# A change to a kernel

A Trainium2 kernel in raw Bass. Each change is traced through the code before it is run; then its result is given, and at the end why.

## The inputs

From the reference program:

~~~python
D_MODEL = 1024
BATCH = 1
SEQ = 128
DEPTH = 1
DEC_BATCH = 1
DEC_SEQ = 128
PAST_LEN = 128
GRID_W = 64
D_S5 = 768
S5_H = 16
N_S5_GROUPS = D_S5 // S5_H
S5_STATE = 64
D_FNET = D_MODEL - D_S5
N_FNET_GROUPS = 4
FNET_GW = D_FNET // N_FNET_GROUPS
N_EXPERTS = 32
TOP_K = 4
D_FF = D_MODEL
SWIGLU_LIMIT = 7.0
SWIGLU_ALPHA = 1.702
RMS_EPS = 1e-6
DT_MIN = 1e-3
DT_MAX = 1e-1
POS_TEMP = 10000.0
kernel_name = 'hymba_s5_fnet_moe_diffusion_step'
_drawn_inputs = setup_inputs
def setup_inputs(seed: int = 0) -> dict:
    key = jax.random.key(seed)
    ks = jax.random.split(key, 32)
    f32 = jnp.float32
    def nrm(k, shape, scale):
        return scale * jax.random.normal(k, shape, f32)
    G, P, H, E, D = N_S5_GROUPS, S5_STATE, S5_H, N_EXPERTS, D_MODEL
    lam_im = jnp.broadcast_to(jnp.pi * jnp.arange(P, dtype=f32), (DEPTH, 2, G, P)) + nrm(ks[7], (DEPTH, 2, G, P), 0.01)
    return {
        'x_prompt': nrm(ks[0], (BATCH, SEQ, D), 1.0),
        'x_sample': nrm(ks[1], (DEC_BATCH, DEC_SEQ, D), 1.0),
        'c': nrm(ks[2], (DEC_BATCH, D), 1.0),
        'state_s5_re': nrm(ks[3], (DEC_BATCH, DEPTH, 2, G, P), 0.3),
        'state_s5_im': nrm(ks[4], (DEC_BATCH, DEPTH, 2, G, P), 0.3),
        'c_ctx': nrm(ks[5], (D,), 1.0),
        'w_ada': nrm(ks[6], (DEPTH, D, 6 * D), D ** -0.5),
        'b_ada': nrm(ks[8], (DEPTH, 6 * D), 0.01),
        'norm1_g': 1.0 + nrm(ks[9], (DEPTH, D), 0.02),
        'w_in': nrm(ks[10], (DEPTH, D, D), D ** -0.5),
        's5_lam_re': -0.5 + nrm(ks[11], (DEPTH, 2, G, P), 0.01),
        's5_lam_im': lam_im,
        's5_log_dt': jax.random.uniform(ks[12], (DEPTH, 2, G), f32, math.log(DT_MIN), math.log(DT_MAX)),
        's5_b_re': nrm(ks[13], (DEPTH, 2, G, P, H), (2 * H) ** -0.5),
        's5_b_im': nrm(ks[14], (DEPTH, 2, G, P, H), (2 * H) ** -0.5),
        's5_c_re': nrm(ks[15], (DEPTH, 2, G, H, P), (2 * P) ** -0.5),
        's5_c_im': nrm(ks[16], (DEPTH, 2, G, H, P), (2 * P) ** -0.5),
        's5_d': nrm(ks[17], (DEPTH, D_S5), 1.0),
        's5_w_glu': nrm(ks[18], (DEPTH, D_S5, D_S5), D_S5 ** -0.5),
        'w_fnet': nrm(ks[19], (DEPTH, N_FNET_GROUPS, FNET_GW, FNET_GW), FNET_GW ** -0.5),
        'w_out': nrm(ks[20], (DEPTH, D, D), D ** -0.5),
        'norm2_g': 1.0 + nrm(ks[21], (DEPTH, D), 0.02),
        'w_router': nrm(ks[22], (DEPTH, D, E), D ** -0.5),
        'b_router': nrm(ks[23], (DEPTH, E), 0.01),
        'w_gate': nrm(ks[24], (DEPTH, E, D, D_FF), D ** -0.5),
        'b_gate': nrm(ks[25], (DEPTH, E, D_FF), 0.01),
        'w_up': nrm(ks[26], (DEPTH, E, D, D_FF), D ** -0.5),
        'b_up': nrm(ks[27], (DEPTH, E, D_FF), 0.01),
        'w_down': nrm(ks[28], (DEPTH, E, D_FF, D), D_FF ** -0.5),
        'b_down': nrm(ks[29], (DEPTH, E, D), 0.01),
        'norm_f_g': 1.0 + nrm(ks[30], (D,), 0.02),
    }
def setup_inputs(seed=0):
    import zlib
    import numpy as np
    out = dict(_drawn_inputs(seed))
    spreads = {}
    factors = {'s5_lam_re': 3.835,
     'b_router': 3.139,
     'b_gate': 8.0,
     'b_up': 8.0,
     'b_down': 8.0,
     'norm_f_g': 2.764}
    for name, (base, spread) in spreads.items():
        noise = np.random.default_rng([zlib.crc32(name.encode()), seed]).standard_normal(out[name].shape)
        drawn = base * np.exp(spread * noise) if base else spread * noise
        out[name] = __import__('jax').numpy.asarray(drawn.astype(out[name].dtype))
    for name, factor in factors.items():
        out[name] = (out[name] * factor).astype(out[name].dtype)
    return out
~~~

## The kernel

This version passes the check below. Parts that the changes do not touch are left out, as marked.

~~~python
import math
from contextlib import ExitStack
import numpy as np
import concourse.bass as bass
from concourse import mybir
F32 = mybir.dt.float32
BF16 = mybir.dt.bfloat16
I32 = mybir.dt.int32
ALU = mybir.AluOpType
ACT = mybir.ActivationFunctionType
AX = mybir.AxisListType
P = 128
D = 1024
L = 128
KD = D // P
CH = 4
NC = L // CH
G = 48
NP = G // 2
HS = 16
ST = 64
DS5 = G * HS
NCT = DS5 // P
TC = 2 * NC
NE = 32
SL_ = 64
NR = NE + 4 * 2 * L // SL_
NRT = NR + 1
HALF = 512
MODW = 256
SPLIT = 8
EPS = 1e-6
TWO_PI = 2.0 * math.pi
C1 = 6.28125
C2 = float(np.float32(np.round((TWO_PI - C1) * 2.0 ** 20) / 2.0 ** 20))
C3 = TWO_PI - C1 - C2
ROUND_MAGIC = 1.5 * 2.0 ** 23
NSLOT = 8
K_ROWS = KD
def pair_slot(e, m):
    return (3 * e + m) % (NSLOT // 2)
_C = {}
# ... lines 43 to 47 left out
CW = _w
def constant_tile():
    t = np.zeros((P, CW), np.float32)
    def put(name, a):
        t[:a.shape[0], _C[name][0]:_C[name][0] + a.shape[1]] = a
# ... lines 53 to 62 left out
    tt = CH * (r % NC) + r // NC
# ... lines 64 to 70 left out
    put("iota", np.tile(np.arange(256.0), (P, 1)))
    put("eye", np.tile(np.eye(NE), (4, 1)))
    return t
def position_table():
    t = np.arange(L)
    q = D // 4
    omega = (np.float32(1.0) / np.float32(10000.0) ** (np.arange(q, dtype=np.float32) / np.float32(q))).astype(np.float32)
    def emb(p):
        a = p.astype(np.float32)[:, None] * omega[None]
        return np.concatenate([np.sin(a), np.cos(a)], -1)
    return np.concatenate([emb(t // 64), emb(t % 64)], -1).astype(np.float32)
def build(nc, cst_d, pos_d, x_prompt, x_sample, c_lat, st_re, st_im, c_ctx, w_ada, b_ada, norm1_g, w_in,
# ... lines 83 to 86 left out
    with ctx:
        BASE = 16512
        SLOT = 4 * D * 4
        RING = BASE
        E_OFF = RING + 3 * SLOT
        W_OFF = RING + 6 * SLOT
        R_OFF = W_OFF + 8 * D * 4
        top = [0]
        def at(name, off, shape, dt=F32):
            n = int(np.prod(shape[1:])) * (2 if dt == BF16 else 4)
            top[0] = max(top[0], off + n)
            return nc.alloc_sbuf_tensor_at(name, shape, dt, offset=off)
# ... lines 99 to 102 left out
        U = at("U", E_OFF + 30720, [P, G, TC])
        DU = at("DU", E_OFF + 30720 + 12288, [P, NP, TC])
# ... lines 105 to 110 left out
        SL = at("SL", W_OFF, [P, 2, 2, NC + 1, G])
# ... lines 112 to 114 left out
        GT = at("GT", R_OFF, [P, G, P])
# ... lines 116 to 119 left out
        h2 = at("h2", R_OFF, [P, 2, D])
        bdn = at("bdn", R_OFF + 8192, [NE, D])
        braw = at("braw", R_OFF + 12288, [96, 2, D])
        MISC = R_OFF + 20480
        T_OFF = R_OFF + 24576
        T = at("T", T_OFF, [P, NP, CH * HS])
        bias3 = at("bias3", T_OFF, [96, 2, D], BF16)
        wrt = at("wrt", T_OFF + 4096, [P, KD, NE])
        G_OFF = T_OFF + 6144
        tmpg = at("tmpg", G_OFF, [P, CH, HS, NP])
        KK = at("KK", G_OFF, [P, 6, 7 * HS])
        tmpc = at("tmpc", G_OFF + 6144, [P, 5, HS, NP])
        SM = G_OFF + 6144 + 7680
        wglu = at("wglu", G_OFF, [P, NCT, DS5])
        X_OFF = G_OFF + 18432
        x_tok = at("x_tok", X_OFF, [P, 2, D])
        mod = at("mod", X_OFF + 8192, [P, 6 * MODW])
        HT_OFF = X_OFF + 8192 + 6144
        hT = at("hT", HT_OFF, [P, KD, 256])
        ycT = at("ycT", HT_OFF, [P, KD, 256])
        CO = HT_OFF + 8192
        cst = at("cst", CO, [P, CW])
# ... lines 142 to 153 left out
        sqj = at("sqj", R_OFF + 12288, [P, D])
        otmp = at("otmp", R_OFF + 10240, [P, HALF])
        g2s = at("g2s", HT_OFF, [P, D])
        gfs = at("gfs", HT_OFF + 4096, [P, D])
        assert top[0] <= 229344, top[0]
        def C(name, rows=slice(None)):
            a, b = _C[name]
            return cst[rows, a:b]
        PT = at("PT", SM, [P, 288])
        natL = at("natL", T_OFF, [96, P])
        natS = at("natS", T_OFF + 512, [96, P])
        natT = at("natT", T_OFF + 1024, [G, 2, ST])
        natD = at("natD", T_OFF + 1536, [NP, 2, CH, HS])
        natCc = at("natCc", T_OFF + 2048, [16, P])
        rawT = at("rawT", T_OFF + 2560, [G, 2])
        rawD = at("rawD", T_OFF + 2592, [NP, 2, HS])
        Ap = at("Ap", SM + 1152, [P, 2, 5, G])
        Fp = at("Fp", SM + 1152 + 1920, [P, 2, CH, G])
        sc = at("sc", T_OFF + 2752, [P, 16, G])
        cT = at("cT", T_OFF + 2752 + 3072, [P, 16])
        Xs = at("Xs", G_OFF, [P, HALF])
        XT = at("XT", G_OFF + 2048, [P, 4, P])
        gcl = at("gcl", G_OFF + 4096, [P, HALF])
        sgm = at("sgm", G_OFF + 6144, [P, HALF])
        upc = at("upc", G_OFF + 8192, [P, HALF])
        acts = at("acts", G_OFF + 10240, [P, HALF])
        actT = at("actT", G_OFF + 12288, [P, 4, P])
        ys = at("ys", G_OFF + 14336, [P, HALF])
        sel = at("sel", G_OFF + 16384, [P, 2, SL_])
        selw = at("selw", G_OFF + 16384 + 512, [P, 2, 2, SL_])
        selb = at("selb", G_OFF + 16384 + 1536, [96, SL_], BF16)
        selT = at("selT", T_OFF + 5120, [P, 2 * P])
        lg = at("lg", MISC, [P, 2, NE])
        m8 = at("m8", MISC + 256, [P, 2, 8])
        gt = at("gt", MISC + 320, [P, 2, NE])
        eq = [at(f"eq{i}", MISC + 576 + 256 * i, [P, 2, NE]) for i in range(2)]
        ex = at("ex", MISC + 1088, [P, 2, NE])
        rank = at("rank", MISC + 1344, [P, 2, NE])
        comb = at("comb", MISC + 1600, [P, 2, NE])
        r1c = at("r1c", MISC + 1856, [P, 8])
        cnt = at("cnt", MISC + 1888, [NE, 8])
        cmp = at("cmp", MISC + 1920, [NE, 52])
        brt_f = at("brt_f", MISC + 2944, [1, 64])
        tbl = at("tbl", MISC + 2144, [1, 160], I32)
        brt = at("brt", MISC + 2784, [1, NE])
        combT = at("combT", T_OFF + 5120, [NE, 256])
        r1 = at("r1", G_OFF + 4096, [96, 2, D])
        ps = ctx.enter_context(nc.psum_tensor("ps", [P, 8, HALF], F32))
        kd_dram = nc.dram_tensor("k_windows", [G * HS, 7 * HS], F32, kind="Internal").ap()
        S = {}
        def sem(name):
            if name not in S:
                S[name] = ctx.enter_context(nc.semaphore(name))
            return S[name]
        NB = 5
        STAGES = (("params", 1), ("B", 4), ("Cc", 4), ("gt0", 6), ("gt1", 6), ("m12", 1),
# ... lines 210 to 219 left out
        def bank(stage, i=0):
            return ps[:, (first[stage] + i) % NB, :]
        def claim(pe, stage, i=0):
            n = first[stage] + i
            if n >= NB:
                pe.wait_ge(bank_drained[n % NB], n // NB)
            return ps[:, n % NB, :]
        def filled(eng, stage, i=0):
            eng.wait_ge(bank_full, first[stage] + i + 1)
            return ps[:, (first[stage] + i) % NB, :]
        def drained(ins, stage, i=0):
            ins.then_inc(bank_drained[(first[stage] + i) % NB], 1)
        OUT = [[ps[:, 2 * tau + dh, :] for dh in range(2)] for tau in range(2)]
        pG, pU, pX, pT = (ps[:, b, :] for b in (4, 5, 6, 7))
        early = [("ada", 0, 0), ("ada", 0, 1), ("ada", 1, 0), ("ada", 1, 1), ("w_in", 0, 0), ("w_in", 0, 1)]
        early += [("ada", j, b) for j in range(2, 6) for b in range(2)]
        early_id = {u: n + 1 for n, u in enumerate(early)}
        early_in = [sem(f"early_in{i}") for i in range(3)]
        early_used = [sem(f"early_used{i}") for i in range(3)]
        def early_wait(eng, unit):
            n = early_id[unit]
            eng.wait_ge(early_in[n % 3], 16 * (n // 3 + (1 if n % 3 else 2)))
            return ring[n % 3]
        def early_release(ins, unit):
            ins.then_inc(early_used[early_id[unit] % 3], 1)
        def mod_bank(j):
            col = (j % 2) * MODW
            return ps[:, 5 if j == 5 else 5 + j // 2, col:col + MODW]
        block = ctx.enter_context(nc.Block())
        def tok_rows(j, s):
            b = (j % 2) * 64 + s * 32
            return slice(b, b + 32), j // 2
        def store_tokens(eng, j):
            for s, t in ((0, y_prompt), (1, y_sample)):
                rows, tau = tok_rows(j, s)
                eng.dma_start(t[0].rearrange("(c j) d -> j c d", j=CH)[j], h2[rows, tau, :]).then_inc(sem("y_out"), 16)
        W6 = [(w_gate, 0), (w_gate, 1), (w_up, 0), (w_up, 1), (w_down, 0), (w_down, 1)]
        UNITS = ("g0", "g1", "u0", "u1", "d0", "d1")
        unit_in = [sem(f"expert_{u}_in") for u in UNITS]
        unit_used = [sem(f"expert_{u}_used") for u in UNITS]
        def halves(w, e, b):
            return w[0, e].rearrange("(b k p) c -> b p k c", b=2, p=P)[b]
        @block.sync
        def _(sp):
            def load(dst, src, s):
                sp.dma_start(dst, src).then_inc(sem(s), 16)
# ... lines 266 to 310 left out
            def first_expert(i):
                if i < 3:
                    last = max(n for n in early_id.values() if n % 3 == i)
                    sp.wait_ge(early_used[i], last // 3 + 1)
                sp.dma_start(ring[i][:, :, :], halves(W6[i][0], 0, W6[i][1])).then_inc(unit_in[i], 16)
# ... lines 316 to 338 left out
            def refill(e, phase, i, done, done_before):
                sp.wait_ge(unit_in[i], 16 * e)
                if i >= 2:
                    sp.wait_ge(unit_used[i - 2], done)
                else:
                    sp.wait_ge(unit_used[i + 4], done_before)
                w = W6[i][0][0].rearrange("e (b k p) c -> e b p k c", b=2, p=P)
                sp.dma_start(ring[2 * pair_slot(phase, i // 2) + i % 2][:, :, :],
                             w[bass.ds(e, 1), W6[i][1]].rearrange("e p k c -> (e p) k c")).then_inc(unit_in[i], 16)
            def first_round(e):
                return sp.value_load(tbl[0:1, bass.ds(e + 2 * NRT, 1)], min_val=1, max_val=NR)
# ... lines 350 to 367 left out
        def scan(eng, chain, parts):
            count = [0]
            last = [0] * len(parts)
            def put(i, ins):
                count[0] += 1
                ins.then_inc(chain, 1)
                last[i] = count[0]
            def settle(i):
                if last[i]:
                    eng.wait_ge(chain, last[i])
# ... lines 378 to 402 left out
            for i in range(len(parts)):
                settle(i)
        def loc_out(copy, b, kb, r):
            for d in range(2):
                o = SL[:, r, d, 1 - d:1 - d + NC, 8 * kb:8 * kb + 8].rearrange("p c x -> p x c")
                ins = copy(o, b[:, d * 256:(d + 1) * 256].rearrange("p (x c) -> p x c", c=NC))
            return ins
        def twice(b):
            return b.rearrange("p (g h) -> p g h", h=HS).unsqueeze(2).broadcast_to([64, 24, 2, HS])
        def zc_view(i):
            return zc[:, :, P * i:P * (i + 1)].rearrange("p j (g h) -> p g j h", h=HS)
        @block.gpsimd
        def _(pool):
            n = [0]
            def link(ins):
                n[0] += 1
                ins.then_inc(sem("pool_chain"), 1)
                pool.wait_ge(sem("pool_chain"), n[0])
# ... lines 421 to 424 left out
            pool.wait_ge(sem("small_in"), 16 * 8)
            pool.tensor_copy(natT[:, :, :], rawT[:, :].unsqueeze(2).broadcast_to([G, 2, ST])).then_inc(sem("nat_rep"), 1)
            pool.tensor_copy(natD[:, :, :, :], rawD[:, :, :].unsqueeze(2).broadcast_to([NP, 2, CH, HS]))\
                .then_inc(sem("nat_rep"), 1)
# ... lines 429 to 478 left out
            pool.sem_inc(sem("bias_rest"), 1)
            pool.tensor_copy(bias3[32:64, :, :], r1[32:64, :, :]).then_inc(sem("bias_second"), 1)
            pool.wait_ge(sem("bias_third"), 1)
            link(pool.tensor_tensor(r1[64:96, :, :], r1[64:96, :, :], bias3[64:96, :, :], ALU.subtract))
            pool.tensor_copy(bias3[64:96, :, :], r1[64:96, :, :]).then_inc(sem("bias_last"), 1)
            pool.wait_ge(sem("bias_second"), 1)
            pool.wait_ge(sem("bias_last"), 1)
            pool.sem_inc(sem("bias_ready"), 1)
        @block.tensor
        def _(pe):
            ident = C("ident")
            def tr(out, src):
                k = src.shape[0]
                return pe.transpose(out, src, ident[0:k, 0:k])
            def full(ins):
                ins.then_inc(bank_full, 1)
# ... lines 495 to 531 left out
            def gt_tables(d):
                pe.wait_ge(sem("gm_ready"), d + 1)
                g = gm[d][:, :, :, :, :].rearrange("p r j h k -> p (r j h) k")
                for i in range(6):
                    b = claim(pe, f"gt{d}", i)
                    for n in range(4):
                        ins = tr(b[:, n * P:(n + 1) * P], g[:, :, 4 * i + n])
                    full(ins)
            def spread(stage, rows):
                for q in range(4):
                    b = claim(pe, stage, q)
                    full(pe.matmul(b[:, 0:MODW], C("ssel", slice(32 * q, 32 * q + 32)), rows[32 * q:32 * q + 32, :],
                                   start=True, stop=True))
# ... lines 545 to 558 left out
            def turn_tokens(stage, src, ready):
                pe.wait_ge(sem(ready), 8)
                for i in range(4):
                    b = claim(pe, stage, i)
                    for k in range(2):
                        for tau in range(2):
                            ins = tr(b[:, k * 256 + tau * P:k * 256 + (tau + 1) * P],
                                     src[:, tau, (2 * i + k) * P:(2 * i + k + 1) * P])
                    full(ins)
# ... lines 568 to 708 left out
            for tau in range(2):
                for dh in range(2):
                    b = claim(pe, "o", 2 * tau + dh)
                    for k in range(KD):
                        ins = pe.matmul(b, ycT[:, k, tau * P:(tau + 1) * P], wout[:, k, dh * HALF:(dh + 1) * HALF],
                                        start=(k == 0), stop=(k == KD - 1))
                    full(ins)
            spread("gs2", mod[:, 4 * MODW:5 * MODW])
            spread("sh2", mod[:, 3 * MODW:4 * MODW])
            mod_chunk(5)
            turn_tokens("h2T", h2, "h2_ready")
            pe.wait_ge(sem("route_in"), 16 * 3)
            pe.wait_ge(sem("h2T_ready"), 4)
            b = claim(pe, "lg")
            for tau in range(2):
                o = b[:, tau * NE:(tau + 1) * NE]
                pe.matmul(o, C("ones", slice(0, 1)), brt[:, :], start=True, stop=False)
                for k in range(KD):
                    ins = pe.matmul(o, hT[:, k, tau * P:(tau + 1) * P], wrt[:, k, :], start=False, stop=(k == KD - 1))
            full(ins)
            pe.wait_ge(sem("gainf_in"), 32)
            pe.wait_ge(sem("mod_rows"), 6)
            for q in range(4):
                rows = slice(32 * q, 32 * q + 32)
                b = claim(pe, "end", q)
                pe.matmul(b[:, 0:MODW], C("ssel", rows), mod[rows, 5 * MODW:6 * MODW], start=True, stop=True)
                full(pe.matmul(b[:, MODW:2 * MODW], C("ssel", rows), gains[rows, 0, :], start=True, stop=True))
            pe.wait_ge(sem("mask_ready"), 1)
            b = claim(pe, "rk")
            pe.matmul(b[:, 0:NE], C("triu"), gt[:, 0, :], start=True, stop=True)
            pe.matmul(b[:, NE:2 * NE], C("ones"), gt[:, 0, :], start=True, stop=False)
            pe.matmul(b[:, NE:2 * NE], C("triu"), gt[:, 1, :], start=False, stop=True)
            for tau in range(2):
                ins = pe.matmul(b[0:NE, 64:65], gt[:, tau, :], C("ones")[:, 0:1], start=(tau == 0), stop=(tau == 1))
            full(ins)
            pe.wait_ge(sem("rounds_ready"), 1)
            b = claim(pe, "cu")
            full(pe.matmul(b[0:NE, 0:1], C("triu", slice(0, NE))[:, 0:NE], cnt[:, 1:2], start=True, stop=True))
            pe.wait_ge(sem("cmp_ready"), 1)
            b = claim(pe, "tb")
            pe.matmul(b[0:1, 0:NRT], C("ones", slice(0, NE))[:, 0:1], cmp[:, 0:NRT], start=True, stop=True)
            pe.matmul(b[0:1, NRT:2 * NRT], cnt[:, 1:2], cmp[:, 0:NRT], start=True, stop=True)
            pe.matmul(b[0:1, 2 * NRT + NE:2 * NRT + NE + 1], cnt[:, 1:2], C("ones", slice(0, NE))[:, 0:1], start=True, stop=True)
            full(pe.matmul(b[0:1, 2 * NRT:2 * NRT + NE], cnt[:, 1:2], C("triu", slice(0, NE))[:, 0:NE],
                           start=True, stop=True))
            pe.wait_ge(sem("comb_ready"), 1)
            b = claim(pe, "cb")
            for tau in range(2):
                ins = tr(b[0:NE, tau * P:(tau + 1) * P], comb[:, tau, :])
            full(ins)
            pe.wait_ge(sem("tables"), 1)
            total = pe.value_load(tbl[0:1, 2 * NRT + NE:2 * NRT + NE + 1], min_val=NE, max_val=NR)
            def gather(r):
                pe.wait_ge(sem("sel_ready"), r + 1)
                for tau in range(2):
                    for dh in range(2):
                        ins = pe.matmul(pX[64 * dh:64 * dh + 64, :], sel[:, tau, :],
                                        h2[:, tau, dh * HALF:(dh + 1) * HALF], start=(tau == 0), stop=(tau == 1),
                                        skip_group_check=True)
                ins.then_inc(sem("gathered"), 1)
            def turn_x(r):
                pe.wait_ge(sem("Xs_ready"), r + 1)
                for n in range(4):
                    ins = tr(pT[:, n * P:(n + 1) * P], Xs[:, n * P:(n + 1) * P])
                ins.then_inc(sem("X_turned"), 1)
            def scatter(r):
                pe.wait_ge(sem("ys_ready"), r + 2)
                pe.wait_ge(sem("selT_ready"), r + 2)
                for tau in range(2):
                    for dh in range(2):
                        rows = slice(64 * dh, 64 * dh + 64)
                        ins = pe.matmul(OUT[tau][dh], selT[rows, tau * P:(tau + 1) * P], ys[rows, :],
                                        start=False, stop=False, skip_group_check=True)
                ins.then_inc(sem("scattered"), 1)
            def expert_round(R, e, phase):
                def w(i):
                    return ring[2 * pair_slot(phase, i // 2) + i % 2]
                pe.wait_ge(sem("XT_ready"), R + 1)
                pe.wait_ge(sem("selb_ready"), R + 1)
                for m, out in ((0, pG), (1, pU)):
                    if m == 1:
                        pe.wait_ge(sem("selT_ready"), R + 1)
                    for fh in range(2):
                        pe.matmul(out[64 * fh:64 * fh + 64, :], selb[:, :], bias3[:, m, fh * HALF:(fh + 1) * HALF],
                                  start=True, stop=False, skip_group_check=True)
                    for k in range(KD):
                        i = 2 * m + k // 4
                        if k % 4 == 0:
                            pe.wait_ge(unit_in[i], 16 * e + 16)
                        for fh in range(2):
                            ins = pe.matmul(out[64 * fh:64 * fh + 64, :], XT[:, k % 4, (k // 4) * 64:(k // 4) * 64 + 64],
                                            w(i)[:, k % 4, fh * HALF:(fh + 1) * HALF], start=False,
                                            stop=(k == KD - 1), skip_group_check=True)
                        if k % 4 == 3:
                            ins.then_inc(unit_used[i], 1)
                    if m == 0:
                        pe.wait_ge(sem("ys_ready"), R + 1)
                        gather(R + 1)
                scatter(R - 1)
                pe.wait_ge(sem("act_ready"), R + 1)
                for n in range(4):
                    ins = tr(pG[:, n * P:(n + 1) * P], acts[:, n * P:(n + 1) * P])
                ins.then_inc(sem("act_turned"), 1)
                turn_x(R + 1)
                pe.wait_ge(sem("selw_ready"), R + 1)
                for tau in range(2):
                    ins = tr(pU[:, tau * P:(tau + 1) * P], selw[:, tau, :, :].rearrange("p a b -> p (a b)"))
                ins.then_inc(sem("sel_turned"), 1)
                pe.wait_ge(sem("actT_ready"), R + 1)
                for k in range(KD):
                    i = 4 + k // 4
                    if k % 4 == 0:
                        pe.wait_ge(unit_in[i], 16 * e + 16)
                    for dh in range(2):
                        ins = pe.matmul(pX[64 * dh:64 * dh + 64, :], actT[:, k % 4, (k // 4) * 64:(k // 4) * 64 + 64],
                                        w(i)[:, k % 4, dh * HALF:(dh + 1) * HALF], start=(k == 0), stop=(k == KD - 1),
                                        skip_group_check=True)
                    if k % 4 == 3:
                        ins.then_inc(unit_used[i], 1)
            gather(0)
            pe.wait_ge(sem("combT_ready"), 1)
            for bb in range(NB):
                pe.wait_ge(bank_drained[bb], len([n for n in range(njobs) if n % NB == bb]))
            for tau in range(2):
                for dh in range(2):
                    ins = pe.matmul(OUT[tau][dh], combT[:, tau * P:(tau + 1) * P], bdn[:, dh * HALF:(dh + 1) * HALF],
                                    start=True, stop=False, skip_group_check=True)
            ins.then_inc(sem("combT_used"), 1)
            turn_x(0)
            pe.wait_ge(sem("bias_ready"), 1)
            def round_start(e):
                return pe.value_load(tbl[0:1, bass.ds(e + 2 * NRT, 1)], min_val=0, max_val=NR)
            with pe.Fori(0, NE // 4) as quad:
                for phase in range(4):
                    e = 4 * quad + phase
                    with pe.Fori(round_start(e), round_start(e + 1)) as R:
# ... lines 845 to 847 left out
        def _(act):
# ... lines 849 to 855 left out
            for i in range(4):
                b = filled(act, "Cc", i)
                ins = act.copy(Ct[:, 4 * i:4 * i + 4, :], b[:, 0:384].rearrange("p (h x) -> p h x", x=96))
                drained(ins, "Cc", i)
            act.wait_ge(bank_drained[(first["Cc"] + 3) % NB], (first["Cc"] + 3) // NB + 1)
            act.sem_inc(sem("Ct_ready"), 4)
            act.wait_ge(sem("pos_added"), 4)
            for tau in range(2):
                act.activation(h_tok[:, tau, :], x_tok[:, tau, :], ACT.Square, accum_out=ss[:, tau:tau + 1])\
                    .then_inc(sem("ss_ready"), 1)
            for d in range(2):
# ... lines 867 to 869 left out
                for i in range(6):
                    b = filled(act, f"gt{d}", i)
                    k = d * NP + 4 * i
                    drained(act.copy(GT[:, k:k + 4, :], b.rearrange("p (k x) -> p k x", x=P)), f"gt{d}", i)
            act.wait_ge(bank_drained[(first["gt1"] + 5) % NB], (first["gt1"] + 5) // NB + 1)
            act.sem_inc(sem("GT_ready"), 12)
            for i in (1, 3):
                b = filled(act, "hT", i)
                ins = act.copy(hT[:, 2 * i:2 * i + 2, :], b.rearrange("p (k x) -> p k x", x=256))
                drained(ins, "hT", i)
                act.wait_ge(bank_drained[(first["hT"] + i) % NB], (first["hT"] + i) // NB + 1)
                act.sem_inc(sem("hT_ready"), 1)
            def copy_signal(dst, src, stage, i, s):
                drained(act.copy(dst, src), stage, i)
                n = first[stage] + i
                act.wait_ge(bank_drained[n % NB], n // NB + 1)
                act.sem_inc(sem(s), 1)
# ... lines 887 to 943 left out
            for tau in range(2):
                act.wait_ge(sem("x2_ready"), 2 * tau + 2)
                act.activation(sqj[:, :], x_tok[:, tau, :], ACT.Square, accum_out=ss[:, tau:tau + 1])\
                    .then_inc(sem("ss_ready"), 1)
                act.wait_ge(sem("ss_ready"), 3 + tau)
# ... lines 949 to 955 left out
            for q in range(4):
                b = filled(act, "end", q)
                act.copy(g2s[:, q * MODW:(q + 1) * MODW], b[:, 0:MODW]).then_inc(sem("g2_ready"), 1)
                copy_signal(gfs[:, q * MODW:(q + 1) * MODW], b[:, MODW:2 * MODW], "end", q, "gainf_ready")
            act.wait_ge(sem("bias_rest"), 1)
            act.copy(bias3[64:96, :, :], r1[64:96, :, :]).then_inc(sem("bias_third"), 1)
            act.wait_ge(sem("tables"), 1)
            total = act.value_load(tbl[0:1, 2 * NRT + NE:2 * NRT + NE + 1], min_val=NE, max_val=NR)
            def empty_x(r):
                act.wait_ge(sem("gathered"), r + 1)
                act.copy(Xs[:, :], pX).then_inc(sem("Xs_ready"), 1)
            empty_x(0)
            with act.Fori(0, total) as R:
                act.wait_ge(sem("gcl_ready"), R + 1)
                act.activation(sgm[:, :], gcl[:, :], ACT.Sigmoid, scale=1.702).then_inc(sem("sgm_ready"), 1)
                empty_x(R + 1)
                act.wait_ge(sem("sel_turned"), R + 1)
                act.copy(selT[:, :], pU[:, 0:2 * P]).then_inc(sem("selT_ready"), 1)
                act.wait_ge(unit_used[5], R + 1)
                act.copy(ys[:, :], pX).then_inc(sem("ys_ready"), 1)
            for tau in range(2):
                act.wait_ge(sem("x3_ready"), 2 * tau + 2)
                act.activation(sqj[:, :], x_tok[:, tau, :], ACT.Square, accum_out=ss[:, tau:tau + 1])\
                    .then_inc(sem("ss_ready"), 1)
                act.wait_ge(sem("ss_ready"), 5 + tau)
            act.wait_ge(sem("ms_ready"), 3)
            act.activation(ss[:, 4:6], ss[:, 2:4], ACT.Sqrt).then_inc(sem("rms_ready"), 1)
            act.wait_ge(sem("y_ready"), 2)
            for j in (2, 3):
# ... lines 985 to 988 left out
        def _(dve):
            n_ = [0]
            def link(ins):
                n_[0] += 1
                ins.then_inc(sem("dve_chain"), 1)
                dve.wait_ge(sem("dve_chain"), n_[0])
            def tt(o, a, b_, op):
                link(dve.tensor_tensor(o, a, b_, op))
            def copy_signal(dst, src, stage, i, s):
                drained(dve.tensor_copy(dst, src), stage, i)
                n = first[stage] + i
                dve.wait_ge(bank_drained[n % NB], n // NB + 1)
                dve.sem_inc(sem(s), 1)
# ... lines 1002 to 1032 left out
            A = lambda r, m: Ap[:, r, m, :]
            tt(A(0, 1), v(4), v(9), ALU.mult)
            tt(A(1, 1), v(4), v(8), ALU.mult)
            def cmul(ore, oim, ar, ai, br, bi, t):
                tt(ore, ar, br, ALU.mult)
                tt(t, ai, bi, ALU.mult)
                tt(ore, ore, t, ALU.subtract)
                tt(oim, ar, bi, ALU.mult)
                tt(t, ai, br, ALU.mult)
                tt(oim, oim, t, ALU.add)
# ... lines 1043 to 1067 left out
            def bbx_fill(d):
                j0 = CH - 1 if d == 0 else 0
                if d == 0:
                    dve.wait_ge(sem("cleared"), 4)
                else:
                    dve.wait_ge(bank_full, first["gt0"] + 6)
                    link(dve.memset(bbx[1][:, :, :, :, :], 0.0))
                for g2 in range(2):
                    rows = slice(64 * g2, 64 * g2 + 64)
                    for r in range(2):
                        link(dve.tensor_copy(bbx[d][rows, :, r, g2, :].rearrange("p k h -> p h k"), gm[d][rows, r, j0, :, :]))
                dve.sem_inc(sem("bbx_ready"), 1)
# ... lines 1080 to 1087 left out
            def norm_scale(nth):
                dve.wait_ge(sem("ss_ready"), 2 * nth)
                link(dve.tensor_scalar(ss[:, 2:4], ss[:, 0:2], 1.0 / D, EPS, ALU.mult, ALU.add))
                dve.sem_inc(sem("ms_ready"), 1)
                dve.wait_ge(sem("rms_ready"), nth)
                link(dve.reciprocal(ss[:, 6:8], ss[:, 4:6]))
            def mod_rows(j, gain=None):
                dve.wait_ge(sem("mod_filled"), (2, 2, 4, 4, 5, 6)[j])
                m = mod[:, j * MODW:(j + 1) * MODW]
                tt(m, mod_bank(j), m, ALU.add)
                if gain is not None:
                    link(dve.scalar_tensor_tensor(out=m, in0=m, scalar=1.0, in1=gains[:, gain, :], op0=ALU.add, op1=ALU.mult))
                dve.sem_inc(sem("mod_rows"), 1)
# ... lines 1101 to 1241 left out
            link(dve.reciprocal(r1c[:, 6:8], r1c[:, 4:6]))
            tt(comb[:, :, :], ex[:, :, :], wide(r1c[:, 6:8].unsqueeze(2)), ALU.mult)
            dve.sem_inc(sem("comb_ready"), 1)
            b = filled(dve, "rk")
            link(dve.tensor_copy(cnt[:, 0:1], b[0:NE, 64:65]))
            link(dve.scalar_tensor_tensor(out=rank[:, :, :], in0=b[:, 0:2 * NE].rearrange("p (t e) -> p t e", e=NE),
                                          scalar=1.0, in1=gt[:, :, :], op0=ALU.add, op1=ALU.mult))
            dve.sem_inc(bank_drained[first["rk"] % NB], 1)
            link(dve.tensor_scalar(rank[:, :, :], rank[:, :, :], -1.0, None, ALU.add))
            link(dve.tensor_scalar(cnt[:, 1:2], cnt[:, 0:1], float(SL_), 1.0, ALU.is_gt, ALU.add))
            for n in range(2, 2 * L // SL_):
                link(dve.scalar_tensor_tensor(out=cnt[:, 1:2], in0=cnt[:, 0:1], scalar=float(n * SL_), in1=cnt[:, 1:2],
                                              op0=ALU.is_gt, op1=ALU.add))
            dve.sem_inc(sem("rounds_ready"), 1)
            b = filled(dve, "cu")
            tt(cnt[:, 4:5], b[0:NE, 0:1], cnt[:, 1:2], ALU.add)
            dve.sem_inc(bank_drained[first["cu"] % NB], 1)
            link(dve.tensor_scalar(cmp[:, 0:NRT], C("iota", slice(0, NE))[:, 0:NRT], cnt[:, 4:5], None, ALU.is_ge))
            dve.sem_inc(sem("cmp_ready"), 1)
            b = filled(dve, "tb")
            link(dve.tensor_scalar(tbl[:, 0:NRT], b[0:1, 0:NRT], float(NE - 1), None, ALU.min))
            tt(brt_f[:, 0:NRT], C("iota", slice(0, 1))[:, 0:NRT], b[0:1, NRT:2 * NRT], ALU.subtract)
            link(dve.tensor_scalar(tbl[:, NRT:2 * NRT], brt_f[:, 0:NRT], float(SL_), None, ALU.mult))
            link(dve.tensor_copy(tbl[:, 2 * NRT:2 * NRT + 1 + NE], b[0:1, 2 * NRT:2 * NRT + 1 + NE]))
            dve.sem_inc(bank_drained[first["tb"] % NB], 1)
            dve.sem_inc(sem("tables"), 1)
            b = filled(dve, "cb")
            link(dve.tensor_copy(combT[:, :], b[0:NE, 0:256]))
            dve.sem_inc(bank_drained[first["cb"] % NB], 1)
            dve.sem_inc(sem("combT_ready"), 1)
            total = dve.value_load(tbl[0:1, 2 * NRT + NE:2 * NRT + NE + 1], min_val=NE, max_val=NR)
            lo = _C["iota"][0]
            def expert_of(r):
                e = dve.value_load(tbl[0:1, bass.ds(r, 1)], min_val=0, max_val=NE - 1)
                base = dve.value_load(tbl[0:1, bass.ds(r + NRT, 1)], min_val=0, max_val=256 - SL_)
                return e, cst[:, bass.ds(base + lo, SL_)]
            def select(r):
                e, slots = expert_of(r)
                for tau in range(2):
                    ins = dve.tensor_scalar(sel[:, tau, :], slots, rank[:, tau, bass.ds(e, 1)], None, ALU.is_equal)
                ins.then_inc(sem("sel_ready"), 1)
                return e
            def select_weighted(r):
                e, slots = expert_of(r)
                for tau in range(2):
                    for n in range(2):
                        ins = dve.tensor_scalar(selw[:, tau, n, :], slots, rank[:, tau, bass.ds(e, 1)],
                                                comb[:, tau, bass.ds(e, 1)], ALU.is_equal, ALU.mult)
                ins.then_inc(sem("selw_ready"), 1)
            def bias_row(e):
                dve.tensor_copy(selb[:, :], cst[0:96, bass.ds(e + _C["eye"][0], 1)].broadcast_to([96, SL_]))\
                    .then_inc(sem("selb_ready"), 1)
            bias_row(select(0))
            dve.memset(ys[:, :], 0.0).then_inc(sem("ys_ready"), 1)
            dve.wait_ge(sem("combT_used"), 1)
            dve.memset(selT[:, :], 0.0).then_inc(sem("selT_ready"), 1)
            dve.wait_ge(sem("X_turned"), 1)
            dve.tensor_copy(XT[:, :, :], pT.rearrange("p (n x) -> p n x", x=P)).then_inc(sem("XT_ready"), 1)
            with dve.Fori(0, total) as R:
                dve.wait_ge(sem("gathered"), R + 1)
                e1 = select(R + 1)
                select_weighted(R)
                dve.wait_ge(unit_used[1], R + 1)
                dve.tensor_scalar(gcl[:, :], pG, 7.0, None, ALU.min).then_inc(sem("gcl_ready"), 1)
                dve.wait_ge(unit_used[3], R + 1)
                dve.tensor_scalar(upc[:, :], pU, 7.0, -7.0, ALU.min, ALU.max).then_inc(sem("upc_ready"), 1)
                dve.wait_ge(sem("upc_ready"), R + 1)
                dve.wait_ge(sem("gcl_ready"), R + 1)
                dve.scalar_tensor_tensor(out=upc[:, :], in0=upc[:, :], scalar=1.0, in1=gcl[:, :], op0=ALU.add,
                                         op1=ALU.mult).then_inc(sem("glin_ready"), 1)
                bias_row(e1)
                dve.wait_ge(sem("glin_ready"), R + 1)
                dve.wait_ge(sem("sgm_ready"), R + 1)
                dve.tensor_tensor(acts[:, :], upc[:, :], sgm[:, :], ALU.mult).then_inc(sem("act_ready"), 1)
                dve.wait_ge(sem("act_turned"), R + 1)
                dve.tensor_copy(actT[:, :, :], pG.rearrange("p (n x) -> p n x", x=P)).then_inc(sem("actT_ready"), 1)
                dve.wait_ge(sem("X_turned"), R + 2)
                dve.tensor_copy(XT[:, :, :], pT.rearrange("p (n x) -> p n x", x=P)).then_inc(sem("XT_ready"), 1)
                dve.wait_ge(sem("sel_turned"), R + 1)
            dve.wait_ge(sem("scattered"), total + 1)
            dve.wait_ge(sem("g2_ready"), 4)
            for tau in range(2):
                for dh in range(2):
                    tt(Xs[:, :], OUT[tau][dh], g2s[:, dh * HALF:(dh + 1) * HALF], ALU.mult)
                    x = x_tok[:, tau, dh * HALF:(dh + 1) * HALF]
                    tt(x, x, Xs[:, :], ALU.add)
                    dve.sem_inc(sem("x3_ready"), 1)
            norm_scale(3)
            dve.wait_ge(sem("gainf_ready"), 4)
            for tau in range(2):
                link(dve.scalar_tensor_tensor(out=h2[:, tau, :], in0=x_tok[:, tau, :], scalar=ss[:, 6 + tau:7 + tau],
                                              in1=gfs[:, :], op0=ALU.mult, op1=ALU.mult))
                dve.sem_inc(sem("y_ready"), 1)
_INS = ['x_prompt', 'x_sample', 'c', 'state_s5_re', 'state_s5_im', 'c_ctx', 'w_ada', 'b_ada', 'norm1_g', 'w_in',
        's5_lam_re', 's5_lam_im', 's5_log_dt', 's5_b_re', 's5_b_im', 's5_c_re', 's5_c_im', 's5_d', 's5_w_glu',
        'w_fnet', 'w_out', 'norm2_g', 'w_router', 'b_router', 'w_gate', 'b_gate', 'w_up', 'b_up', 'w_down',
        'b_down', 'norm_f_g']
_OUTS = [(1, L, D), (1, L, D), (1, 1, 2, G, ST), (1, 1, 2, G, ST)]
def kernel(**inputs):
    import concourse.bacc as bacc
    from concourse.bass_utils import run_bass_kernel_spmd
    nc = bacc.Bacc("TRN2", target_bir_lowering=False, num_devices=1)
    arrays, args = {}, []
    for name, a in [("constants", constant_tile()), ("positions", position_table())] + \
# ... lines 1346 to 1348 left out
        args.append(nc.dram_tensor(f"in_{name}", a.shape, mybir.dt.from_np(a.dtype), kind="ExternalInput").ap())
    for i, shape in enumerate(_OUTS):
        args.append(nc.dram_tensor(f"out_{i}", shape, F32, kind="ExternalOutput").ap())
# ... lines 1352 to 1355 left out
~~~

## The check

Each version is built for the chip and then run in the instruction-level simulator with its race detector on. The run must end, and the outputs must be finite and agree with the reference within bounds. A version can fail by a data race, a semaphore race, a deadlock, NaN or inf, wrong values, a read of memory that it has not written, or a refusal by the build. The simulator fills memory that was never written with NaN and refuses most reads of bytes that still belong to an earlier tile. The race detector takes semaphore waits and drains, with what follows from them, as order. Queue order serves between TensorE's matmuls and transposes, except in the row-tile case below; on another engine it does not order a compute instruction's write after an earlier compute instruction's read, whatever the distance. It also counts as data races, when nothing orders them, two engines on one PSUM bank and 32-partition quadrant, reads included; two matmuls from different row tiles of one tiling mode into one bank and quadrant; and two Pool instructions in which different Q7 cores both read or both write the same 16 partitions, the cores being counted from each operand's start partition. A wait on an engine's compute instruction covers its earlier compute instructions. Most reads of SBUF or PSUM bytes last written under another tensor's name are refused, padding included.

## Change 1, to the kernel above

~~~diff
--- before.py
+++ after.py
@@ -23,10 +23,11 @@
 NCT = DS5 // P
 TC = 2 * NC
 NE = 32
-SL_ = 64
+SL_ = 32
 NR = NE + 4 * 2 * L // SL_
 NRT = NR + 1
 HALF = 512
+QU = D // 4
 MODW = 256
 SPLIT = 8
 EPS = 1e-6
@@ -171,17 +172,17 @@
         Fp = at("Fp", SM + 1152 + 1920, [P, 2, CH, G])
         sc = at("sc", T_OFF + 2752, [P, 16, G])
         cT = at("cT", T_OFF + 2752 + 3072, [P, 16])
-        Xs = at("Xs", G_OFF, [P, HALF])
-        XT = at("XT", G_OFF + 2048, [P, 4, P])
-        gcl = at("gcl", G_OFF + 4096, [P, HALF])
-        sgm = at("sgm", G_OFF + 6144, [P, HALF])
-        upc = at("upc", G_OFF + 8192, [P, HALF])
-        acts = at("acts", G_OFF + 10240, [P, HALF])
-        actT = at("actT", G_OFF + 12288, [P, 4, P])
-        ys = at("ys", G_OFF + 14336, [P, HALF])
+        Xs = at("Xs", G_OFF, [P, QU])
+        XT = at("XT", G_OFF + 1024, [P, 2, P])
+        gcl = at("gcl", G_OFF + 2048, [P, QU])
+        sgm = at("sgm", G_OFF + 3072, [P, QU])
+        upc = at("upc", G_OFF + 4096, [P, QU])
+        acts = at("acts", G_OFF + 5120, [P, QU])
+        actT = at("actT", G_OFF + 6144, [P, 2, P])
+        ys = at("ys", G_OFF + 14336, [P, QU])
         sel = at("sel", G_OFF + 16384, [P, 2, SL_])
-        selw = at("selw", G_OFF + 16384 + 512, [P, 2, 2, SL_])
-        selb = at("selb", G_OFF + 16384 + 1536, [96, SL_], BF16)
+        selw = at("selw", G_OFF + 16384 + 256, [P, 2, 4, SL_])
+        selb = at("selb", G_OFF + 16384 + 1280, [96, SL_], BF16)
         selT = at("selT", T_OFF + 5120, [P, 2 * P])
         lg = at("lg", MISC, [P, 2, NE])
         m8 = at("m8", MISC + 256, [P, 2, 8])
@@ -192,10 +193,10 @@
         comb = at("comb", MISC + 1600, [P, 2, NE])
         r1c = at("r1c", MISC + 1856, [P, 8])
         cnt = at("cnt", MISC + 1888, [NE, 8])
-        cmp = at("cmp", MISC + 1920, [NE, 52])
-        brt_f = at("brt_f", MISC + 2944, [1, 64])
-        tbl = at("tbl", MISC + 2144, [1, 160], I32)
-        brt = at("brt", MISC + 2784, [1, NE])
+        cmp = at("cmp", MISC + 1920, [NE, 68])
+        brt_f = at("brt_f", MISC + 3008, [1, 68])
+        tbl = at("tbl", MISC + 2208, [1, 168], I32)
+        brt = at("brt", MISC + 2880, [1, NE])
         combT = at("combT", T_OFF + 5120, [NE, 256])
         r1 = at("r1", G_OFF + 4096, [96, 2, D])
         ps = ctx.enter_context(nc.psum_tensor("ps", [P, 8, HALF], F32))
@@ -229,8 +230,9 @@
             return ps[:, (first[stage] + i) % NB, :]
         def drained(ins, stage, i=0):
             ins.then_inc(bank_drained[(first[stage] + i) % NB], 1)
-        OUT = [[ps[:, 2 * tau + dh, :] for dh in range(2)] for tau in range(2)]
-        pG, pU, pX, pT = (ps[:, b, :] for b in (4, 5, 6, 7))
+        OUT = [[ps[:, dq, tau * QU:(tau + 1) * QU] for dq in range(4)] for tau in range(2)]
+        pG, pU, pX, pY = (ps[:, b, 0:QU] for b in (4, 5, 6, 7))
+        pA, pS, pT = (ps[:, b, QU:2 * QU] for b in (4, 5, 6))
         early = [("ada", 0, 0), ("ada", 0, 1), ("ada", 1, 0), ("ada", 1, 1), ("w_in", 0, 0), ("w_in", 0, 1)]
         early += [("ada", j, b) for j in range(2, 6) for b in range(2)]
         early_id = {u: n + 1 for n, u in enumerate(early)}
@@ -761,23 +763,23 @@
             def gather(r):
                 pe.wait_ge(sem("sel_ready"), r + 1)
                 for tau in range(2):
-                    for dh in range(2):
-                        ins = pe.matmul(pX[64 * dh:64 * dh + 64, :], sel[:, tau, :],
-                                        h2[:, tau, dh * HALF:(dh + 1) * HALF], start=(tau == 0), stop=(tau == 1),
+                    for dq in range(4):
+                        ins = pe.matmul(pX[32 * dq:32 * dq + 32, :], sel[:, tau, :],
+                                        h2[:, tau, dq * QU:(dq + 1) * QU], start=(tau == 0), stop=(tau == 1),
                                         skip_group_check=True)
                 ins.then_inc(sem("gathered"), 1)
             def turn_x(r):
                 pe.wait_ge(sem("Xs_ready"), r + 1)
-                for n in range(4):
+                for n in range(2):
                     ins = tr(pT[:, n * P:(n + 1) * P], Xs[:, n * P:(n + 1) * P])
                 ins.then_inc(sem("X_turned"), 1)
             def scatter(r):
                 pe.wait_ge(sem("ys_ready"), r + 2)
                 pe.wait_ge(sem("selT_ready"), r + 2)
                 for tau in range(2):
-                    for dh in range(2):
-                        rows = slice(64 * dh, 64 * dh + 64)
-                        ins = pe.matmul(OUT[tau][dh], selT[rows, tau * P:(tau + 1) * P], ys[rows, :],
+                    for dq in range(4):
+                        rows = slice(32 * dq, 32 * dq + 32)
+                        ins = pe.matmul(OUT[tau][dq], selT[rows, tau * P:(tau + 1) * P], ys[rows, :],
                                         start=False, stop=False, skip_group_check=True)
                 ins.then_inc(sem("scattered"), 1)
             def expert_round(R, e, phase):
@@ -786,42 +788,39 @@
                 pe.wait_ge(sem("XT_ready"), R + 1)
                 pe.wait_ge(sem("selb_ready"), R + 1)
                 for m, out in ((0, pG), (1, pU)):
-                    if m == 1:
-                        pe.wait_ge(sem("selT_ready"), R + 1)
-                    for fh in range(2):
-                        pe.matmul(out[64 * fh:64 * fh + 64, :], selb[:, :], bias3[:, m, fh * HALF:(fh + 1) * HALF],
+                    for fq in range(4):
+                        pe.matmul(out[32 * fq:32 * fq + 32, :], selb[:, :], bias3[:, m, fq * QU:(fq + 1) * QU],
                                   start=True, stop=False, skip_group_check=True)
                     for k in range(KD):
                         i = 2 * m + k // 4
                         if k % 4 == 0:
                             pe.wait_ge(unit_in[i], 16 * e + 16)
-                        for fh in range(2):
-                            ins = pe.matmul(out[64 * fh:64 * fh + 64, :], XT[:, k % 4, (k // 4) * 64:(k // 4) * 64 + 64],
-                                            w(i)[:, k % 4, fh * HALF:(fh + 1) * HALF], start=False,
+                        for fq in range(4):
+                            ins = pe.matmul(out[32 * fq:32 * fq + 32, :], XT[:, k % 2, (k // 2) * 32:(k // 2) * 32 + 32],
+                                            w(i)[:, k % 4, fq * QU:(fq + 1) * QU], start=False,
                                             stop=(k == KD - 1), skip_group_check=True)
                         if k % 4 == 3:
                             ins.then_inc(unit_used[i], 1)
                     if m == 0:
-                        pe.wait_ge(sem("ys_ready"), R + 1)
                         gather(R + 1)
                 scatter(R - 1)
                 pe.wait_ge(sem("act_ready"), R + 1)
-                for n in range(4):
-                    ins = tr(pG[:, n * P:(n + 1) * P], acts[:, n * P:(n + 1) * P])
+                for n in range(2):
+                    ins = tr(pA[:, n * P:(n + 1) * P], acts[:, n * P:(n + 1) * P])
                 ins.then_inc(sem("act_turned"), 1)
                 turn_x(R + 1)
                 pe.wait_ge(sem("selw_ready"), R + 1)
                 for tau in range(2):
-                    ins = tr(pU[:, tau * P:(tau + 1) * P], selw[:, tau, :, :].rearrange("p a b -> p (a b)"))
+                    ins = tr(pS[:, tau * P:(tau + 1) * P], selw[:, tau, :, :].rearrange("p a b -> p (a b)"))
                 ins.then_inc(sem("sel_turned"), 1)
                 pe.wait_ge(sem("actT_ready"), R + 1)
                 for k in range(KD):
                     i = 4 + k // 4
                     if k % 4 == 0:
                         pe.wait_ge(unit_in[i], 16 * e + 16)
-                    for dh in range(2):
-                        ins = pe.matmul(pX[64 * dh:64 * dh + 64, :], actT[:, k % 4, (k // 4) * 64:(k // 4) * 64 + 64],
-                                        w(i)[:, k % 4, dh * HALF:(dh + 1) * HALF], start=(k == 0), stop=(k == KD - 1),
+                    for dq in range(4):
+                        ins = pe.matmul(pY[32 * dq:32 * dq + 32, :], actT[:, k % 2, (k // 2) * 32:(k // 2) * 32 + 32],
+                                        w(i)[:, k % 4, dq * QU:(dq + 1) * QU], start=(k == 0), stop=(k == KD - 1),
                                         skip_group_check=True)
                     if k % 4 == 3:
                         ins.then_inc(unit_used[i], 1)
@@ -830,9 +829,9 @@
             for bb in range(NB):
                 pe.wait_ge(bank_drained[bb], len([n for n in range(njobs) if n % NB == bb]))
             for tau in range(2):
-                for dh in range(2):
-                    ins = pe.matmul(OUT[tau][dh], combT[:, tau * P:(tau + 1) * P], bdn[:, dh * HALF:(dh + 1) * HALF],
-                                    start=True, stop=False, skip_group_check=True)
+                for dq in range(4):
+                    ins = pe.matmul(OUT[tau][dq], combT[:, tau * P:(tau + 1) * P], bdn[:, dq * QU:(dq + 1) * QU],
+                                    start=(tau == 0), stop=False, skip_group_check=True)
             ins.then_inc(sem("combT_used"), 1)
             turn_x(0)
             pe.wait_ge(sem("bias_ready"), 1)
@@ -970,9 +969,9 @@
                 act.activation(sgm[:, :], gcl[:, :], ACT.Sigmoid, scale=1.702).then_inc(sem("sgm_ready"), 1)
                 empty_x(R + 1)
                 act.wait_ge(sem("sel_turned"), R + 1)
-                act.copy(selT[:, :], pU[:, 0:2 * P]).then_inc(sem("selT_ready"), 1)
+                act.copy(selT[:, :], pS).then_inc(sem("selT_ready"), 1)
                 act.wait_ge(unit_used[5], R + 1)
-                act.copy(ys[:, :], pX).then_inc(sem("ys_ready"), 1)
+                act.copy(ys[:, :], pY).then_inc(sem("ys_ready"), 1)
             for tau in range(2):
                 act.wait_ge(sem("x3_ready"), 2 * tau + 2)
                 act.activation(sqj[:, :], x_tok[:, tau, :], ACT.Square, accum_out=ss[:, tau:tau + 1])\
@@ -1284,9 +1283,9 @@
             def select_weighted(r):
                 e, slots = expert_of(r)
                 for tau in range(2):
-                    for n in range(2):
-                        ins = dve.tensor_scalar(selw[:, tau, n, :], slots, rank[:, tau, bass.ds(e, 1)],
-                                                comb[:, tau, bass.ds(e, 1)], ALU.is_equal, ALU.mult)
+                    ins = dve.tensor_scalar(selw[:, tau, :, :], slots.unsqueeze(1).broadcast_to([P, 4, SL_]),
+                                            rank[:, tau, bass.ds(e, 1)], comb[:, tau, bass.ds(e, 1)],
+                                            ALU.is_equal, ALU.mult)
                 ins.then_inc(sem("selw_ready"), 1)
             def bias_row(e):
                 dve.tensor_copy(selb[:, :], cst[0:96, bass.ds(e + _C["eye"][0], 1)].broadcast_to([96, SL_]))\
@@ -1314,18 +1313,17 @@
                 dve.wait_ge(sem("sgm_ready"), R + 1)
                 dve.tensor_tensor(acts[:, :], upc[:, :], sgm[:, :], ALU.mult).then_inc(sem("act_ready"), 1)
                 dve.wait_ge(sem("act_turned"), R + 1)
-                dve.tensor_copy(actT[:, :, :], pG.rearrange("p (n x) -> p n x", x=P)).then_inc(sem("actT_ready"), 1)
+                dve.tensor_copy(actT[:, :, :], pA.rearrange("p (n x) -> p n x", x=P)).then_inc(sem("actT_ready"), 1)
                 dve.wait_ge(sem("X_turned"), R + 2)
                 dve.tensor_copy(XT[:, :, :], pT.rearrange("p (n x) -> p n x", x=P)).then_inc(sem("XT_ready"), 1)
                 dve.wait_ge(sem("sel_turned"), R + 1)
             dve.wait_ge(sem("scattered"), total + 1)
             dve.wait_ge(sem("g2_ready"), 4)
             for tau in range(2):
-                for dh in range(2):
-                    tt(Xs[:, :], OUT[tau][dh], g2s[:, dh * HALF:(dh + 1) * HALF], ALU.mult)
-                    x = x_tok[:, tau, dh * HALF:(dh + 1) * HALF]
-                    tt(x, x, Xs[:, :], ALU.add)
-                    dve.sem_inc(sem("x3_ready"), 1)
+                o = h2[:, tau, :].rearrange("p (q c) -> p q c", q=4)
+                tt(o, ps[:, 0:4, tau * QU:(tau + 1) * QU], g2s[:, :].rearrange("p (q c) -> p q c", q=4), ALU.mult)
+                tt(x_tok[:, tau, :], x_tok[:, tau, :], h2[:, tau, :], ALU.add)
+                dve.sem_inc(sem("x3_ready"), 2)
             norm_scale(3)
             dve.wait_ge(sem("gainf_ready"), 4)
             for tau in range(2):
~~~

### Trace

1. The hunks in order.
- `SL_` 64 to 32, so `NR` = 32 + 1024/32 = 64 and `NRT` = 65; new `QU` = 256.
- `Xs`, `XT`, `gcl`, `sgm`, `upc`, `acts`, `actT` shrink to 1024 bytes and are repacked from `G_OFF`; `ys` shrinks in place; `selw` becomes [P, 2, 4, 32]; `selb` moves.
- `cmp`, `brt_f`, `tbl`, `brt` are resized or moved in `MISC`.
- `OUT[tau][dq]` is bank `dq`, column half `tau`; `pG, pU, pX, pY` are the low halves of banks 4 to 7; `pA, pS, pT` are the high halves of banks 4, 5, 6.
- `gather`, `turn_x`, `scatter`: four 32-row pieces, two transposes.
- `expert_round`: the waits on `selT_ready` and `ys_ready` at R + 1 are removed; transposes go to `pA`, `pS`; the down product goes to `pY`.
- `combT` matmuls: `start=(tau == 0)`.
- ScalarE reads `pS` and `pY`.
- `select_weighted`: one broadcast instruction per `tau`.
- VectorE reads `pA`; the final sum uses `h2` as scratch and increments `x3_ready` by 2.

2. Do the tables fit? `cmp` is 272 bytes from 1920 to 2192; `tbl` is 672 bytes from 2208 to 2880; `brt` runs 2880 to 3008; `brt_f` runs 3008 to 3280, under the 4096 bytes before `T_OFF`. `tbl` needs 2·65 + 33 = 163 entries of 168. Stage `tb` writes columns up to 162 of a 512-column bank. The count loop `range(2, 8)` plus the first test covers thresholds 32 to 224, giving at most 8 rounds for 256 tokens. No overlap and no overrun.

3. SBUF names in the `G_OFF` region. `sel` takes 16384 to 16640, `selw` 16640 to 17664, `selb` 17664 to 17728, below `X_OFF` at 18432. `r1` spans 4096 to 12288 and, of the repacked buffers, now overlaps `upc`, `acts`, `actT` only. Their first writes follow `unit_used[3]`, which follows `pe.wait_ge(sem("bias_ready"), 1)`, and `bias_ready` follows the last Pool read of `r1`. Each buffer is written whole under its own name before a read: `Xs` by `empty_x`, `XT` from `pT`, `actT` from `pA`. These addresses are clean.

4. Index layout. After `gather`, `pX[32*dq + s, c]` holds slot s, feature 256·dq + c. Transposing 128-column block n gives `XT[c', n, 32*dq + s]` = feature 256·dq + 128·n + c', so k = 2·dq + n. For k = 0: `XT[:, 0, 0:32]`; k = 5: `XT[:, 1, 64:96]`, feature 640 + c'; k = 7: `XT[:, 1, 96:128]`. This matches `XT[:, k % 2, (k // 2) * 32:...]`, and `actT` follows the same map. `selw` holds four copies, so rows 32·dq to 32·dq + 31 of `selT` all carry the slot weights that `scatter` needs.

5. Accumulation in `OUT`. For bank `dq`, the tau = 0 matmul has `start=True`. The Trainium skill, "PSUM — Partial Sum Buffer", states that such a matmul clears the written-bits over the whole bank on the quadrants it writes, and a later matmul without the flag overwrites where bits are clear. The tau = 1 matmul on columns 256 to 511 therefore overwrites, and `scatter` then adds on both halves. `scatter` uses four row tiles, each into its own bank `dq`; the two `tau` writes of one bank come from one row tile. The transposes into `pA`, `pS`, `pT` come after the groups in `pG`, `pU`, `pX` have stopped, and each group restarts with `start=True`. Values hold.

6. The removed wait on `ys_ready`. It kept `gather(R + 1)` off `pX` while ScalarE read the old down product there. That product now sits in `pY`, bank 7. `gather(R + 1)` against `empty_x(R)`: `turn_x(R)` waited `Xs_ready` R + 1 earlier. The down matmuls of round R against the `ys` copy of round R − 1: `scatter(R - 1)` waits `ys_ready` R + 1, which counts the memset plus copies 0 to R − 1. Closed by that line.

7. The removed wait on `selT_ready`. Does the `m == 1` write of `pU` (bank 5, columns 0 to 255, all four quadrants) race ScalarE's `act.copy(selT[:, :], pS)` of round R − 1 (bank 5, columns 256 to 511)? The same PSUM page states that a different address in one bank and quadrant still collides. TensorE's waits in round 1 before the `pU` bias matmuls: `XT_ready` 2, `selb_ready` 2, `unit_in`, `sel_ready` 3. `XT_ready` 2 follows VectorE's waits on `act_turned` 1, `X_turned` 2 and `sgm_ready` 1; `X_turned` 2 follows `Xs_ready` 2. On ScalarE these precede the `pS` copy of round 0. `sel_ready` 3 follows `sel_turned` 1, `gathered` 2, both TensorE events. `scatter(0)` waits `selT_ready` 2 only after the `pU` group. The refills counted by `unit_in` wait on `unit_used`, also TensorE. So nothing printed orders the two: an open bank conflict from round 1 onward, on every run, since `total` is at least 32.

8. The move of `pT` to bank 6. Before the loop TensorE runs `gather(0)` into `pX`, ScalarE reads it in `empty_x(0)`, and `turn_x(0)` waits `Xs_ready` 1 before writing `pT`: ordered. VectorE waits `X_turned` 1 and reads `pT`; `gather(1)` follows `XT_ready` 1: ordered. In round R, `empty_x(R + 1)` precedes `turn_x(R + 1)` by `Xs_ready` R + 2. VectorE's read of `pT` precedes `gather(R + 2)` by `XT_ready` R + 2. The down matmuls no longer touch bank 6. Bank 6 is safe.

9. Bank 4 and the rest of bank 5. `pA` is written after `act_ready` R + 1, which follows the VectorE reads of `pG` and `pU` through `gcl_ready` and `upc_ready`; so the `pS` write also follows the `pU` read. The read of `pA` precedes the next `pG` write through `actT_ready` R + 1. VectorE's read of `pU` in round R + 1 against ScalarE's `pS` read of round R: `dve.wait_ge(unit_used[3], R + 2)` is raised before `scatter(R)` waits `selT_ready`, and `unit_used[1]` likewise; `sgm_ready` R + 2 is waited only later. This pair on bank 5 is also unordered, and comes after the one in step 7.

10. The tail. After `scattered` reaches `total + 1`, VectorE reads banks 0 to 3 with one PSUM input and writes `h2`; `gather(total)` read `h2` earlier in TensorE order than the last `scatter`, whose call is left out. `x3_ready` goes 2, 4, and ScalarE waits 2, 4: no value in between. The broadcast input in `select_weighted` has shape [128, 4, 32], equal to the output. The bodies of `constant_tile` and the SP refill loop are left out.

11. Weighing. Layout, values, counts and space close. No build refusal shows in the printed lines, though the broadcast on a register-offset slice is new in `select_weighted` and the output at partition 96 is new in `gather` and `expert_round`. The first fault is step 7: in round 1 the TensorE bias matmul into `pU` and the ScalarE read of `pS` from round 0 share bank 5 with no wait between them, the dropped `selT_ready` wait having been the only order. The forecast is a data race reported as a PSUM bank conflict.

Verdict before the run: it fails with a data race (chance of passing: 5 in 100).

### Result

The version failed with a data race.

~~~text
PsumBankConflict: PSUM bank conflict (core 0): PE WRITE(ps) and the earlier Activation READ(ps) both use PSUM bank 5, partitions 0-31, and nothing orders them: the earlier instruction is Activation instruction #85 and engine PE is only synchronized with Activation instructions through #84.
Prior Instruction I-3221 : ACT TensorCopy wait:S[sel_turned]>=R[Activation_tmp_3212] out=[dt.float32@selT_132_set:[[256, 128], [1, 256]]] in=[dt.float32@ps_set+2816:[[4096, 128], [1, 256]]]  update:S[selT_ready]++1
Current Instruction I-2496 :  PE Matmult out=[dt.float32@ps_set+2560:[[4096, 32], [1, 256]]] in=[dt.bfloat16@bias3_83_set+1024:[[2048, 96], [1, 256]], dt.bfloat16@selb_131_set:[[32, 96], [1, 32]]] start_tensor_calc=True stop_tensor_calc=False tile_size=(128, 32) tile_position=(0, 0) 
~~~

## Trying a fix

Step 7 found this fault: the PE bias matmul I-2496 into `pU` meets ACT's I-3221, `act.copy(selT[:, :], pS)`, in bank 5, PE being synchronized only through Activation #84. Restoring the `selT_ready` wait before `pU` also orders step 9's two reads through `unit_used[3]`.

~~~diff
--- before.py
+++ after.py
@@ -789,4 +789,6 @@
                 pe.wait_ge(sem("selb_ready"), R + 1)
                 for m, out in ((0, pG), (1, pU)):
+                    if m == 1:
+                        pe.wait_ge(sem("selT_ready"), R + 1)
                     for fq in range(4):
                         pe.matmul(out[32 * fq:32 * fq + 32, :], selb[:, :], bias3[:, m, fq * QU:(fq + 1) * QU],
~~~

In round R, `selT_ready` at R + 1 counts the memset and the copies of rounds 0 to R - 1, so every earlier `pS` read precedes the `pU` write. The copy needs only `sel_turned` from the previous round, so no cycle of waits arises. Banks 4, 6 and 7 are ordered by printed waits, and `combT_used` orders the combT matmuls before `scatter`. The remaining risk is left-out code and values that the early stop hid. Chance of passing: 88 in 100.

The patched version passed the check.

The run confirms that the restored wait removes the reported conflict and that no second fault followed; the patched version was not run on a chip. The patch cures the fault and gives up the start of the `pU` group before ScalarE's `selT` copy. The forecast's "needs only `sel_turned`" is false: `gcl_ready` and `gathered` are waited earlier in that round on ScalarE. All three precede the `pU` group, so no cycle arises.

## Why change 1 failed

The deciding rule is in the Trainium skill, "PSUM — Partial Sum Buffer": two engines on one bank and quadrant collide even at disjoint columns; on a chip the overlap raises a collision error and mostly gives the reader wrong data. Before the change the `selT_ready` wait protected these lines, and so did the `ys_ready` wait, because ScalarE issues a round's `ys` copy after its `selT` copy.

The trace in hindsight. The forecast was right, and step 7 decided it. Step 11 is false in one clause: the dropped `selT_ready` wait was not the only order. The `ys_ready` wait at R + 1, deleted in the same change, stood before the `pU` group and counted the `ys` copy of round R − 1. Step 6 did not see this second role of that wait.

Step 9's second unordered pair is absent from the patched version. Its pass agrees with step 6 that the `ys_ready` wait can go, once the `selT_ready` wait is kept. On step 11's doubts, the build accepted both the broadcast slice and the output at partition 96. Step 7's remark on refills and step 10's last `scatter` rested partly on left-out lines.

To carry over. When two uses of one PSUM region are split into different columns of the same bank, check each removed wait again by bank and 32-partition quadrant, not by address. A wait between two engines can go only where their uses land in different banks or quadrants, or something else, such as another wait, still orders them.
